# A change to a kernel

A Trainium2 kernel in raw Bass. Each change is traced through the code before it is run; then its result is given, and at the end why.

## The inputs

From the reference program:

~~~python
D_MODEL = 1024
BATCH = 1
SEQ = 256
DEPTH = 2
DEC_BATCH = 8
DEC_SEQ = 1
PAST_LEN = 2048
PAGE_SIZE = 128
D_MIX = D_MODEL
W_A = D_MIX // 4
G_A = 4
CONV_A = 31
W_B = D_MIX // 2
H_B = 4
DH_B = W_B // H_B
CONV_B = 4
MLSTM_CHUNK = 64
W_C = D_MIX // 4
H_C = 4
DH_C = W_C // H_C
CONV_C = 4
RG_C = 8.0
D_IN = 2 * W_A + 2 * W_B + 2 * W_C
SPLITS = [W_A, 2 * W_A, 2 * W_A + W_B, 2 * W_A + 2 * W_B, 2 * W_A + 2 * W_B + W_C]
D_FF = 11 * D_MODEL // 4
N_EXPERTS = 8
TOP_K = 2
D_FF_EXPERT = D_FF // 2
N_DENSE = (DEPTH + 1) // 2
N_MOE = DEPTH // 2
NORM_EPS = 1e-6
LN_EPS = 1e-5
kernel_name = 'hymba_conformer_mlstm_rglru_moe_step'
~~~

The reference program's inputs, by name, type and shape:

~~~text
x_prompt: float32 [1, 256, 1024]
x_sample: float32 [8, 1, 1024]
state_conv_a: float32 [2, 8, 30, 256]
state_conv_b: float32 [2, 8, 3, 512]
state_mlstm_C: float32 [2, 8, 4, 128, 128]
state_mlstm_n: float32 [2, 8, 4, 128]
state_mlstm_m: float32 [2, 8, 4]
state_conv_c: float32 [2, 8, 3, 256]
state_rglru_h: float32 [2, 8, 256]
norm_mix_g: float32 [2, 1024]
w_in: float32 [2, 1024, 2048]
conv_a_w: float32 [2, 31, 256]
conv_a_b: float32 [2, 256]
ln_a_g: float32 [2, 256]
ln_a_b: float32 [2, 256]
conv_b_w: float32 [2, 4, 512]
conv_b_b: float32 [2, 512]
w_q: float32 [2, 4, 128, 128]
w_k: float32 [2, 4, 128, 128]
w_v: float32 [2, 4, 128, 128]
w_ig: float32 [2, 1536, 4]
b_ig: float32 [2, 4]
w_fg: float32 [2, 1536, 4]
b_fg: float32 [2, 4]
gn_b_g: float32 [2, 512]
skip_b: float32 [2, 512]
conv_c_w: float32 [2, 4, 256]
conv_c_b: float32 [2, 256]
w_ra: float32 [2, 4, 64, 64]
b_ra: float32 [2, 256]
w_ix: float32 [2, 4, 64, 64]
b_ix: float32 [2, 256]
lam: float32 [2, 256]
w_out: float32 [2, 1024, 1024]
norm_ffn_g: float32 [2, 1024]
w_gate: float32 [1, 1024, 2816]
w_up: float32 [1, 1024, 2816]
w_down: float32 [1, 2816, 1024]
w_router: float32 [1, 1024, 8]
b_router: float32 [1, 8]
we_gate: float32 [1, 8, 1024, 1408]
we_up: float32 [1, 8, 1024, 1408]
we_down: float32 [1, 8, 1408, 1024]
norm_final_g: float32 [1024]
~~~

## The kernel

This version passes the check below. Parts that the changes do not touch are left out, as marked.

~~~python
from contextlib import ExitStack
import numpy as np
import concourse.bass as bass
from concourse import mybir
F32, F32R, BF16 = mybir.dt.float32, mybir.dt.float32r, mybir.dt.bfloat16
I32, U32 = mybir.dt.int32, mybir.dt.uint32
ALU, ACT, AX = mybir.AluOpType, mybir.ActivationFunctionType, mybir.AxisListType
P = 128
D = 1024
KT = D // P
TP, NB = 256, 8
T = TP + NB
TILES = [(0, P), (P, P), (TP, NB)]
DEPTH = 2
CA, CB, CC = 31, 4, 4
H = 4
# ... lines 17 to 19 left out
EPS, LN_EPS = 1e-6, 1e-5
UNIT = 2048
NRAW, NHI = 6, 3
PB = 512
# ... lines 24 to 46 left out
UNITS = [(n, l, c0, w, ks) for n, l, c0, w, units in GROUPS for ks in units]
# ... lines 48 to 50 left out
FIRST_UNIT = [sum(len(g[4]) for g in GROUPS[:i]) for i in range(len(GROUPS) + 1)]
# ... lines 52 to 54 left out
def freed(g, half=None):
    half = half_of(g) if half is None else half
    return sum(half_of(i) == half for i in range(g + 1))
# ... lines 58 to 62 left out
EU = expert_units()
# ... lines 64 to 68 left out
COLS0 = 272
# ... lines 70 to 75 stand in the diff
    with ctx:
        def sem(name):
            return ctx.enter_context(nc.semaphore(name))
        def sb(name, shape, dt=F32, where=ctx):
            return where.enter_context(nc.sbuf_tensor(name, shape, dt))
# ... lines 81 to 85 left out
        nhi = sb("nhi", [P, KT, T], F32R)
        nlo = sb("nlo", [P, KT, T], F32R)
        ident = sb("ident", [P, P])
        ones = sb("ones", [P, P])
        gmean = sb("gmean", [P, P])
# ... lines 91 to 106 left out
        before = sb("before", [P, P], BF16)
        ones16 = sb("ones16", [P, P], BF16)
# ... lines 109 to 115 stand in the diff
        apad = sb("apad", [P, 2, 30 + T], where=mix)
        ac = sb("ac", [P, 2, T], where=mix)
        sga = sb("sga", [P, 2, T], where=mix)
        xbp = sb("xbp", [P, H, 3 + T], where=mix)
        cb = sb("cb", [P, H, T], where=mix)
        xcp = sb("xcp", [P, 2, 3 + T], where=mix)
        xcv = sb("xcv", [P, 2, T], where=mix)
        gg = sb("gg", [P, 2, T], where=mix)
        ra = sb("ra", [P, 2, T], where=mix)
        ix = sb("ix", [P, 2, T], where=mix)
# ... lines 126 to 140 stand in the diff
        gcol = sb("gcol", [P, H, 2], where=mix)
        gs = sb("gs", [NB, H], where=mix)
        st6 = sb("st6", [P, 3, H, 6], where=mix)
# ... lines 144 to 196 left out
        ps = ctx.enter_context(nc.psum_tensor("ps", [P, 8, PB], F32))
        raw_in = [sem(f"raw_in{i}") for i in range(NRAW)]
        hi_done, lo_done = sem("hi_done"), sem("lo_done")
        used = sem("unit_used")
        free = [sem("half0_free"), sem("half1_free")]
        S = {n: sem(n) for n in (
            "x0_in", "x1_in", "gain_in", "prm_in", "const_done", "lam_exp", "lam_abs", "lam_done",
            "pool_step", "act_step", "dve_step",
            "norm_sq", "norm_ps", "norm_rt", "norm_hi", "norm_lo",
# ... lines 206 to 216 stand in the diff
            "row_out", "col_ps", "col_done", "zero_done", "filled", "xn_done", "xtok_done", "off_done", "sel_done", "tT_hi", "tT_lo", "scattered", "gates_done", "fin_gain",
# ... lines 218 to 229 left out
        def B_(l, r, i, n=1):
            c = l * RB + r
            return prmB[:, i, c:c + n]
# ... lines 233 to 236 left out
        def bank(b, w=PB, p=P):
            return ps[0:p, b, 0:w]
        def token_rows(j, half, m):
# ... lines 240 to 248 stand in the diff
        wt = E[:, :, :].rearrange("p a b -> p (a b)").rearrange("p (j h i) -> p j h i", j=3, h=H)
        block = ctx.enter_context(nc.Block())
        @block.sync
        def _(sp):
# ... lines 253 to 256 left out
            def mixer_weights(l):
                if l > 0:
                    sp.wait_ge(free[0], freed(18))
                    sp.wait_ge(free[1], freed(19))
# ... lines 261 to 303 left out
        def _(pe):
# ... lines 305 to 309 left out
            def route_logits(half):
                if half == 0:
                    pe.wait_ge(S["router_w"], 1)
                pe.wait_ge(free[half], freed(24 + half))
# ... lines 314 to 317 left out
            def route_turns(half):
                pe.wait_ge(free[half], freed(24 + half))
                for j, (t0, m) in enumerate(TILES):
                    for k in range(4):
                        last = pe.transpose(ps[0:m, (4 if half else 1) + j, k * P:(k + 1) * P], xT[:, 4 * half + k, t0:t0 + m], ident[:, :])
                last.then_inc(S["tT_ps"], 1)
# ... lines 324 to 330 stand in the diff
                if before_it is not None:
                    pe.wait_ge(S["norm_rt"], before_it + 1)
                half = half_of(G)
                if freed(G) > 1:
                    pe.wait_ge(free[half], freed(G) - 1)
                for j in range(len(ks)) if units is None else units:
                    u = FIRST_UNIT[G] + j
                    if n is not None:
                        pe.wait_ge(S["norm_hi"], 2 * n + j + 1)
# ... lines 340 to 346 stand in the diff
                            first, end = (j, k) == (0, 0), (j, k) == (len(ks) - 1, len(ks[j]) - 1)
# ... lines 348 to 354 stand in the diff
                        norm(n)
            def conv(b, i, weights, src, state):
                o = bank(b + i, T)
# ... lines 358 to 362 left out
            def gate_weights(l):
                pe.wait_ge(S["mix_w"], 16 * MIX_DMAS * (l + 1))
                pe.wait_ge(S["wk_scaled"], l + 1)
                pe.wait_ge(free[1], freed(20 * l + 1))
# ... lines 367 to 429 left out
            def sample_queries(l, heads_):
# ... lines 431 to 435 left out
                else:
                    pe.wait_ge(S["nq_out"], 2 * l + 1)
# ... lines 438 to 443 left out
            def mixer_scores(l):
                pe.wait_ge(S["E_done"], l + 1)
                pe.wait_ge(S["dec_done"], l + 1)
# ... lines 447 to 463 stand in the diff
                    o = slice((h % 2) * (P + 1), (h % 2 + 1) * (P + 1))
                    pe.matmul(ps[:, 4 + h // 2, o], E[:, h, 0:P], v1[:, 0, h, :], start=True, stop=True)
# ... lines 466 to 469 left out
                last.then_inc(S["num_ps"], 1)
            def mixer_turn_back(l):
                pe.wait_ge(S["h_norm"], l + 1)
                ht = E[:, :, :].rearrange("p a b -> p (a b)").rearrange("p (t c) -> p t c", t=3)
                for h in range(H):
                    for j, (t0, n) in enumerate(TILES):
# ... lines 476 to 498 stand in the diff
                mixer_broadcast(l)
                mixer_keys_turned(l)
# ... lines 501 to 518 stand in the diff
                    group(20 * l + g, nhi, nlo)
                group(20 * l + 2, nhi, nlo, (0,))
                gate_weights(l)
# ... lines 522 to 534 stand in the diff
                if l == 0:
                    for g in range(12):
                        group(6 + g, nhi, nlo)
# ... lines 538 to 564 left out
            def expert(it):
# ... lines 566 to 568 left out
                def into_hidden(c, b):
                    _, g, k0, kt, w = EU[c]
                    ready(c)
                    hi, lo = unit(whi, c, kt, w), unit(low, c, kt, w)
# ... lines 573 to 577 left out
                def down(c):
                    _, g, k0, kt, w = EU[c]
                    ready(c)
                    hi, lo = unit(whi, c, kt, w), unit(low, c, kt, w)
# ... lines 582 to 595 left out
                first = isinstance(it, int) and it == 0
# ... lines 597 to 652 left out
        def _(act):
            steps = [0]
            def step(ins):
                steps[0] += 1
                ins.then_inc(S["act_step"], 1)
            def settle():
                act.wait_ge(S["act_step"], steps[0])
# ... lines 660 to 662 left out
            def hi(u):
                n = UNITS[u][3] * len(UNITS[u][4])
                act.wait_ge(raw_in[u % NRAW], landed(u))
                if u >= NHI:
                    act.wait_ge(used, u - NHI + 1)
                act.activation(whi[:, u % NHI, 0:n], raw[:, u % NRAW, 0:n], ACT.Copy).then_inc(hi_done, 1)
# ... lines 669 to 687 left out
            def layer(l):
                U = FIRST_UNIT[20 * l]
# ... lines 690 to 711 left out
                act.activation(wk, wk, ACT.Copy, scale=float(P) ** -0.5).then_inc(S["wk_scaled"], 1)
# ... lines 713 to 717 left out
                act.activation(gw[:, :, :, 0:H], ps[:, 7, FOLD0:FOLD0 + 4 * H * H].rearrange("p (c g x) -> p c g x", c=2 * H, g=2),
                               ACT.Copy).then_inc(S["gw_done"], 1)
                act.wait_ge(S["cb_ps"], l + 1)
                for i in range(H):
                    last = act.activation(cb[:, i, :], bank(4 + i, T), ACT.Silu, bias=B_(l, 4, i))
# ... lines 723 to 728 stand in the diff
                act.wait_ge(S["gate_f"], 3 * l + 2)
                step(act.activation(rows[:, 2, :], rows[:, 2, :], ACT.Exp, scale=-1.0))
                settle()
                act.activation(rows[:, 2, :], rows[:, 2, :], ACT.Ln, bias=1.0).then_inc(S["gate_ln"], 1)
                act.wait_ge(S["k_ps"], l + 1)
                act.activation(kT[:, :, :], ps[:, 4:8, 0:T], ACT.Copy, scale=float(P) ** -0.5).then_inc(S["k_out"], 1)
                act.wait_ge(S["v_ps"], l + 1)
                act.activation(vT[:, :, :], ps[:, 0:4, 0:T], ACT.Copy).then_inc(S["v_out"], 1)
                act.wait_ge(S["ri_ps"], l + 1)
                for i in range(2):
                    act.activation(ra[:, i, :], bank(4 + i, T), ACT.Sigmoid, bias=C_(l, 5, i)).then_inc(S["ri_done"], 1)
                for i in range(2):
                    act.activation(ix[:, i, :], bank(6 + i, T), ACT.Sigmoid, bias=C_(l, 6, i)).then_inc(S["ri_done"], 1)
# ... lines 742 to 746 left out
                for i in range(2):
                    act.activation(tmp[:, i, :], ra[:, i, :], ACT.Tanh, scale=c8[:, 1, i, l:l + 1]).then_inc(S["rg_act"], 1)
                act.wait_ge(S["rg_act"], 4 * l + 2)
                for i in range(2):
                    act.activation(ra[:, i, :], ra[:, i, :], ACT.Exp, scale=c8[:, 0, i, l:l + 1]).then_inc(S["rg_act"], 1)
                act.wait_ge(S["ct_dve"], 3 * (l + 1))
                act.activation(cols[:, 0:2, 2, :], cols[:, 0:2, 1, :], ACT.Exp, scale=-1.0).then_inc(S["em_done"], 1)
                act.activation(cols[0:NB, 2, 2, :], cols[0:NB, 2, 1, :], ACT.Exp, scale=-1.0).then_inc(S["em_done"], 1)
                act.activation(gs[:, :], cols[0:NB, 2, 0, :], ACT.Exp).then_inc(S["em_done"], 1)
                act.activation(gk[:, 1, :], gk[:, 0, :], ACT.Exp).then_inc(S["em_done"], 1)
                act.wait_ge(S["R_dve"], 3 * (l + 1))
                act.activation(dec[:, :, 0, :], ps[:, 0:4, TP:T], ACT.Exp).then_inc(S["dec_done"], 1)
                for h in range(H):
                    act.activation(E[:, h, 0:TP], E[:, h, 0:TP], ACT.Exp, bias=cols[:, 0, 0, h:h + 1])
# ... lines 761 to 812 stand in the diff
            hi(13)
# ... lines 814 to 818 left out
            for g in range(6):
# ... lines 820 to 822 left out
                act.wait_ge(free[0], freed(6 + 2 * g))
# ... lines 824 to 831 left out
            def expert_hi(it, c):
                _, g, k0, kt, w = EU[c]
# ... lines 834 to 866 left out
            def expert(it):
                first = isinstance(it, int) and it == 0
                def h_(c):
                    if not (first and c < 3):
                        expert_hi(it, c)
# ... lines 872 to 894 left out
                for c in range(10, 15):
                    h_(c)
# ... lines 897 to 904 stand in the diff
# ... lines 905 to 927 left out
        def _(dve):
            steps = [0]
            def step(ins):
                steps[0] += 1
                ins.then_inc(S["dve_step"], 1)
            def settle(back=0):
                dve.wait_ge(S["dve_step"], steps[0] - back)
            def lo(u):
                _, _, _, w, ks = UNITS[u]
                dve.wait_ge(hi_done, u + 1)
                split_low(dve, u, slice(0, len(ks) * w)).then_inc(lo_done, 1)
# ... lines 939 to 1024 left out
            def layer(l):
                U = FIRST_UNIT[20 * l]
# ... lines 1027 to 1034 left out
                lo(U + 3)
                if l == 0:
                    parameters_out()
# ... lines 1038 to 1044 stand in the diff
                dve.wait_ge(S["sga_done"], l + 1)
                dve.wait_ge(free[0], freed(20 * l))
                dve.tensor_tensor(apad[:, :, 30:30 + T], apad[:, :, 30:30 + T], sga[:, :, :], ALU.mult).then_inc(S["apad_done"], 1)
                lo(U + 4)
                lo(U + 5)
                dve.wait_ge(used, U + 4)
                scaled(xbp[:, :, 3:3 + T], 4, 4).then_inc(free[1], 1)
                dve.wait_ge(S["apad_done"], l + 1)
                samples_conv_a(l).then_inc(S["conv_a_done"], 1)
                tmp, sq = rg_temp(0), rg_temp(1)
                def conv_a_taps(part):
                    first, end = TAPS[part:part + 2]
# ... lines 1057 to 1112 left out
                dve.wait_ge(S["nq_out"], 2 * l + 1)
                dve.wait_ge(S["em_done"], 4 * (l + 1))
                eye = ident[0:NB, 0:NB].rearrange("p (o b) -> p o b", o=1).to_broadcast([NB, H, NB])
# ... lines 1116 to 1129 stand in the diff
                settle()
# ... lines 1131 to 1133 left out
                    step(dve.tensor_tensor_scan(xcv[:, i, 0:TP], ra[:, i, 0:TP], ix[:, i, 0:TP], 0.0, ALU.mult, ALU.add))
# ... lines 1135 to 1154 stand in the diff
                    n = TILES[j][1]
                    if j == 2:
                        den, dst = nq[:, :, P], inv[0:n, j, :]
# ... lines 1158 to 1185 left out
                for j, (_, n) in enumerate(TILES):
                    for h in range(H):
# ... lines 1188 to 1240 stand in the diff
                dve.tensor_tensor(xT[:, 4:8, :], xT[:, 4:8, :], ps[:, 4:8, 0:T], ALU.add).then_inc(free[1], 1)
            def expert_lo(it, c):
                _, g, k0, kt, w = EU[c]
                dve.wait_ge(hi_done, it * NU + ND + c + 1)
                split_low(dve, c, slice(0, kt * w)).then_inc(lo_done, 1)
# ... lines 1246 to 1368 left out
            def expert(it):
                first = isinstance(it, int) and it == 0
                def l_(c):
                    if not (first and c < 3):
                        expert_lo(it, c)
# ... lines 1374 to 1379 left out
                def f_low(g, b):
                    w = FGW[g]
                    dve.wait_ge(S["fhi_done"], it * 3 + g + 1)
                    dve.tensor_tensor(flo[:, g % 2, 0:w // P, :], bank(b, w).rearrange("p (k c) -> p k c", k=w // P),
                                      fhi[:, g % 2, 0:w // P, :].bitcast(F32), ALU.subtract).then_inc(S["flo_done"], 1)
# ... lines 1385 to 1393 left out
                for c in range(11, 15):
                    l_(c)
# ... lines 1396 to 1403 stand in the diff
            with dve.Fori(1, NE) as e:
# ... lines 1405 to 1429 left out
        def _(pool):
            steps = [0]
            def step(ins):
                steps[0] += 1
                ins.then_inc(S["pool_step"], 1)
            def settle(back=0):
                pool.wait_ge(S["pool_step"], steps[0] - back)
# ... lines 1437 to 1449 left out
            step(pool.affine_select(out=tri[:, 0, :], in_=tri[:, 0, :], compare_op=ALU.is_ge, fill=NEG, base=0,
# ... lines 1451 to 1456 stand in the diff
            pool.dma_start(brt[:, :], a["b_router"]).then_inc(S["router_in"], 16)
# ... lines 1458 to 1463 left out
            def layer(l):
                if l == 1:
                    pool.wait_ge(free[0], freed(18))
                    pool.wait_ge(free[1], freed(19))
                pool.memset(apad[:, :, 0:30], 0.0).then_inc(S["pads"], 1)
                pool.memset(xbp[:, :, 0:3], 0.0).then_inc(S["pads"], 1)
                pool.memset(xcp[:, :, 0:3], 0.0).then_inc(S["pads"], 1)
# ... lines 1471 to 1476 stand in the diff
                pool.dma_start(Cs[:, :, :, :], a["state_c"][l]).then_inc(S["cs_in"], 16)
# ... lines 1478 to 1482 left out
                pool.memset(v1[:, :, :, P:P + 1], 1.0).then_inc(S["v1_ones"], 1)
                pool.wait_ge(S["q_out"], l + 1)
# ... lines 1485 to 1515 stand in the diff
            layer(0)
# ... lines 1517 to 1522 left out
            for b in range(0, BLOCKS, 5):
                pool.dma_start(xs[b:b + 5].rearrange("b p c -> p b c"), zero[:, :, :].to_broadcast([P, 5, D])).then_inc(S["filled"], 16)
# ... lines 1525 to 1597 left out
    for u, (name, l, c0, w, ks) in enumerate(UNITS):
# ... lines 1599 to 1610 left out
def returned(r):
    channels = lambda t: np.moveaxis(t, (1, 2), (3, 2)).reshape(DEPTH, t.shape[3], -1)
    new = {n: channels(r["new_" + n]) for n in "abch"}
    last = lambda n, w: np.concatenate([r["old_" + n], new[n][:, w - 1:, None, :]], 2)
# ... lines 1615 to 1631 left out
~~~

## The check

Each version is built for the chip and then run in the instruction-level simulator with its race detector on. The run must end, and the outputs must be finite and agree with the reference within bounds. A version can fail by a data race, a semaphore race, a deadlock, NaN or inf, wrong values, a read of memory that it has not written, or a refusal by the build. The simulator fills memory that was never written with NaN and refuses most reads of bytes that still belong to an earlier tile. The race detector takes semaphore waits and drains, with what follows from them, as order. Queue order serves between TensorE's matmuls and transposes, except in the row-tile case below; on another engine it does not order a compute instruction's write after an earlier compute instruction's read, whatever the distance. It also counts as data races, when nothing orders them, two engines on one PSUM bank and 32-partition quadrant, reads included; two matmuls from different row tiles of one tiling mode into one bank and quadrant; and two Pool instructions in which different Q7 cores both read or both write the same 16 partitions, the cores being counted from each operand's start partition. A wait on an engine's compute instruction covers its earlier compute instructions. Most reads of SBUF or PSUM bytes last written under another tensor's name are refused, padding included.

## Change 1, to the kernel above

~~~diff
--- before.py
+++ after.py
@@ -70,6 +70,7 @@
 QK0 = 3 * (P + 1)
 FOLD0 = T
 TAPS = (0, 26, 31)
+ROUND, ROWS = (3, 3, 2), 72
 PRM_DMAS, MIX_DMAS, STORES = 5, 4, 7
 def build(nc, a, out):
     ctx = ExitStack()
@@ -109,7 +110,10 @@
         lam_t = sb("lam_t", [P, 6, 4])
         gw = sb("gw", [P, 2 * H, 2, 32])
         spare = sb("spare", [1, 8])
+        own = sb("own", [P, NB])
         mix = ExitStack()
+        with ExitStack() as early:
+            vr0 = sb("vr0", [P, 3, H, P + 2], F32R, where=early)
         qT = sb("qT", [P, H, T], where=mix)
         kT = sb("kT", [P, H, T], where=mix)
         vT = sb("vT", [P, H, T], where=mix)
@@ -126,15 +130,21 @@
         with ExitStack() as early:
             diag = sb("diag", [P, 16, P], where=early)
         ktok = sb("ktok", [P, 3, H * P], where=mix)
+        with ExitStack() as early:
+            vr1 = sb("vr1", [P, 3, H, P + 2], F32R, where=early)
         v1 = sb("v1", [P, 3, H, P + 1], where=mix)
         E = sb("E", [P, H, 384], where=mix)
         Cs = sb("Cs", [P, H, NB, P + 1], where=mix)
         Cp = sb("Cp", [P, H, P + 1], where=mix)
+        with ExitStack() as early:
+            ks = sb("ks", [P, H * P], F32R, where=early)
+            vs = sb("vs", [P, H, P + 2], F32R, where=early)
+            lw = sb("lw", [P, 3, 4, 64], where=early)
         rows = sb("rows", [H, 7, T], where=mix)
         cols = sb("cols", [P, 3, 3, H], where=mix)
         Qm = sb("Qm", [P, H, NB, NB], where=mix)
         dec = sb("dec", [P, H, 1, NB], where=mix)
-        gsm = sb("gsm", [NB, H, NB], where=mix)
+        lv = sb("lv", [P, 3, 4], where=mix)
         vg = sb("vg", [P, H, 2, P + 1], where=mix)
         qk = sb("qk", [NB, H, NB], where=mix)
         gk = sb("gk", [NB, 3, H], where=mix)
@@ -206,11 +216,11 @@
             "pads", "copied", "mix_w", "ga_in", "sga_done", "apad_done", "gg_in", "gg_done", "sz_done",
             "diag_b", "cb_ps", "cb_done", "xcv_done", "v1_ones", "conv_a_done",
             "fold_ps", "gw_done", "wk_scaled", "gw_zero", "ri_ps", "ri_done", "rg_act", "rg_dve", "rg_sqrt", "rg_done",
-            "lna_ps", "lna_xm", "lna_sq", "lna_rt", "lna_inv", "lna_done",
+            "lna_ps", "lna_xm", "lna_sq", "lna_rt", "lna_inv", "lna_wide", "lna_done",
             "q_ps", "k_ps", "v_ps", "q_out", "k_out", "v_out", "g_ps", "gate_f", "gate_ln", "rows_done",
             "kt_ps", "vt_ps", "ktok_done", "v1_done", "ct_dve", "em_done", "R_ps", "R_dve", "E_done", "dec_done",
             "s_ps", "P_done", "gcol_done", "vg_done", "cp_ps", "cp_out", "nq_ps", "nq_out", "num_ps", "var_done", "sd_done", "h_norm", "hT_ps", "sk_done",
-            "cs_in", "gsm_done", "Vm_done", "outer_ps", "cs_new", "cs_out", "Qm_done",
+            "cs_in", "split_hi", "split_lo", "spread", "cs_dec", "outer_ps", "cs_new", "cs_out", "Qm_done",
             "y_f32", "yb_done", "y_hi", "y_lo", "stored", "y_stored",
             "silu_done", "hhi_done", "hlo_done",
             "moe_const", "router_in", "router_w", "lg_ps", "top_done", "gate_exp", "route_done", "rk_ps", "rounds", "tT_ps", "ms_done",
@@ -240,9 +250,10 @@
             return bank((4 if half else 1) + j, PB, m)
         def rg_temp(k):
             return wq[:, :, :, :].rearrange("p a b c -> p (a b c)")[:, 2 * T * k:2 * T * (k + 1)].rearrange("p (i t) -> p i t", i=2)
-        def value_rows(h):
-            t = (kT, qT)[h % 2][0:NB, :, :].rearrange("p a b -> p (a b)")
-            return t[:, 0:NB * (P + 1)]
+        def spread_rows(r):
+            return (vr0, vr1, vr0)[r][0:ROWS, 0:ROUND[r], :, :]
+        def round_of(r):
+            return slice(3 * r, 3 * r + ROUND[r])
         def block_of(t, b):
             return t[bass.ds(b, 1)].rearrange("b p c -> p (b c)")
         nq = Cp[0:NB, :, :]
@@ -324,7 +335,7 @@
             def split_ready(u):
                 pe.wait_ge(hi_done, u + 1)
                 pe.wait_ge(lo_done, u + 1)
-            def group(G, xhi, xlo, units=None):
+            def group(G, xhi, xlo, units=None, tiles=None):
                 _, l, c0, w, ks = GROUPS[G]
                 n = {0: 0, 6: 1, 20: 2}.get(G)
                 before_it = {1: 0, 7: 1, 21: 2}.get(G)
@@ -340,7 +351,7 @@
                         pe.wait_ge(S["norm_lo"], 2 * n + j + 1)
                     split_ready(u)
                     hi, lo = unit(whi, u, len(ks[j]), w), unit(low, u, len(ks[j]), w)
-                    for i in range(w // P):
+                    for i in range(w // P) if tiles is None else tiles:
                         o = bank(4 * half + i, T)
                         for k, kx in enumerate(ks[j]):
                             c = slice(i * P, (i + 1) * P)
@@ -348,7 +359,8 @@
                             pe.matmul(o, hi[:, k, c], xhi[:, kx, :], start=first, stop=False)
                             pe.matmul(o, hi[:, k, c], xlo[:, kx, :], start=False, stop=False)
                             last = pe.matmul(o, lo[:, k, c], xhi[:, kx, :], start=False, stop=end)
-                    last.then_inc(used, 1)
+                    if tiles is None or tiles[-1] == w // P - 1:
+                        last.then_inc(used, 1)
                     if n is not None and j == 0:
                         if G > 0:
                             pe.wait_ge(free[1], freed(G, 1))
@@ -447,17 +459,31 @@
                 for h in range(H):
                     pe.matmul(ps[:, h, 0:TP], kT[:, h, 0:P], qT[:, h, 0:TP], start=True, stop=True)
                     pe.matmul(ps[:, h, TP:384], kT[:, h, P:TP], qT[:, h, P:TP], start=True, stop=True).then_inc(S["s_ps"], 1)
-            def lna(l, step):
-                if step == 0:
-                    pe.wait_ge(S["conv_a_done"], 3 * (l + 1))
-                    pe.wait_ge(S["v1_done"], 3 * (l + 1))
-                else:
-                    pe.wait_ge(S["lna_sq"], l + 1)
+            def lna_mean(l):
+                pe.wait_ge(S["conv_a_done"], 3 * (l + 1))
+                pe.wait_ge(S["v1_done"], 3 * l + 2)
                 for i in range(2):
-                    last = pe.matmul(bank(4 + i, T), gmean[:, :], (ac if step == 0 else sga)[:, i, :], start=True, stop=True)
+                    last = pe.matmul(bank(4 + i, T), gmean[:, :], ac[:, i, :], start=True, stop=True)
+                last.then_inc(S["lna_ps"], 1)
+            def lna_variance(l):
+                pe.wait_ge(S["lna_sq"], l + 1)
+                pe.wait_ge(S["P_done"], l + 1)
+                for j, (t0, n) in enumerate(TILES):
+                    for i in range(2):
+                        c = 4 * j + 2 * i
+                        last = pe.matmul(ps[0:n, j // 2, c:c + 2], sga[:, i, t0:t0 + n], gmean[:, 0:P:64],
+                                         start=(j != 1 and i == 0), stop=(j > 0 and i == 1))
+                last.then_inc(S["lna_ps"], 1)
+            def lna_back(l):
+                pe.wait_ge(S["lna_wide"], 2 * (l + 1))
+                for i in range(2):
+                    for j, (t0, n) in enumerate(TILES):
+                        w = lw[0:n, j, 2 * i:2 * i + 2, :].rearrange("p g c -> p (g c)")
+                        last = pe.matmul(ps[:, 2 + i, t0:t0 + n], w, ident[0:n, 0:n], start=True, stop=True)
                 last.then_inc(S["lna_ps"], 1)
             def mixer_numerator(l):
-                pe.wait_ge(S["lna_rt"], l + 1)
+                pe.wait_ge(S["lna_xm"], l + 1)
+                pe.wait_ge(S["v1_done"], 3 * (l + 1))
                 pe.wait_ge(S["nq_out"], 2 * (l + 1))
                 pe.wait_ge(S["P_done"], l + 1)
                 for h in range(H):
@@ -476,23 +502,25 @@
                         last = pe.transpose(ps[:, 4 + h, t0:t0 + n], ht[0:n, j, h * P:(h + 1) * P], ident[0:n, 0:n])
                 last.then_inc(S["hT_ps"], 1)
             def mixer_prompt_state(l):
-                pe.wait_ge(free[0], freed(20 * l + 3))
                 pe.wait_ge(S["vg_done"], l + 1)
                 for h in range(H):
-                    pe.matmul(ps[:, h, 0:P + 1], ktok[:, 0, h * P:(h + 1) * P], vg[:, h, 0, :], start=True, stop=False)
-                    last = pe.matmul(ps[:, h, 0:P + 1], ktok[:, 1, h * P:(h + 1) * P], vg[:, h, 1, :], start=False, stop=True)
+                    o = ps[:, 4 + h, T:T + P + 1]
+                    pe.matmul(o, ktok[:, 0, h * P:(h + 1) * P], vg[:, h, 0, :], start=True, stop=False)
+                    last = pe.matmul(o, ktok[:, 1, h * P:(h + 1) * P], vg[:, h, 1, :], start=False, stop=True)
                 last.then_inc(S["cp_ps"], 1)
-            def mixer_samples(l):
-                pe.wait_ge(S["cp_out"], l + 1)
-                for h in range(H):
-                    pe.wait_ge(S["Vm_done"], 4 * l + h + 1)
-                    for j in range(3):
-                        n = 12 * l + 3 * h + j
-                        if 3 * h + j >= 4:
-                            pe.wait_ge(S["cs_new"], n - 3)
-                        w = (3 if j < 2 else 2) * (P + 1)
-                        pe.matmul(ps[:, (3 * h + j) % 4, 0:w], ktok[0:NB, 2, h * P:(h + 1) * P],
-                                  value_rows(h)[:, 3 * j * (P + 1):3 * j * (P + 1) + w], start=True, stop=True).then_inc(S["outer_ps"], 1)
+            def sample_outers(l, r, b):
+                pe.wait_ge(S["spread"], 3 * l + r + 1)
+                pe.wait_ge(S["split_lo"], 2 * (l + 1))
+                if r == 0:
+                    pe.wait_ge(S["cp_out"], l + 1)
+                    pe.wait_ge(S["yb_done"], l + 1)
+                elif r == 1:
+                    pe.wait_ge(S["cs_new"], 3 * l + 1)
+                else:
+                    pe.wait_ge(free[0], freed(20 * l + 4))
+                for h in range(H):
+                    last = pe.matmul(bank(b + h, ROUND[r] * (P + 2)), ks[0:ROWS, h * P:(h + 1) * P], spread_rows(r)[:, :, h, :], start=True, stop=True)
+                last.then_inc(S["outer_ps"], 1)
             def mixers(l):
                 mixer_gates(l)
                 mixer_products(l)
@@ -501,18 +529,29 @@
                 sample_queries(l, (0, 1, 2))
                 mixer_values_turned(l)
                 mixer_scores(l)
-                lna(l, 0)
+                lna_mean(l)
                 sample_queries(l, (3,))
-                lna(l, 1)
+                lna_variance(l)
                 mixer_numerator(l)
-                group(20 * l + 3, nhi, nlo)
+                lna_back(l)
+                group(20 * l + 3, nhi, nlo, (0,), (0, 1))
+                pe.wait_ge(S["lna_done"], l + 1)
+                group(20 * l + 3, nhi, nlo, (0,), (2, 3))
+                group(20 * l + 3, nhi, nlo, (1,))
                 mixer_turn_back(l)
                 mixer_prompt_state(l)
-                mixer_samples(l)
                 pe.wait_ge(S["y_hi"], 3 * l + 2)
                 pe.wait_ge(S["y_lo"], 3 * l + 2)
-                pe.wait_ge(S["cs_new"], 12 * (l + 1))
                 group(20 * l + 4, nhi, nlo, (0,))
+                sample_outers(l, 0, 4)
+                pe.wait_ge(S["y_hi"], 3 * (l + 1))
+                pe.wait_ge(S["y_lo"], 3 * (l + 1))
+                group(20 * l + 4, nhi, nlo, (1,), (0, 1))
+                sample_outers(l, 1, 4)
+                group(20 * l + 4, nhi, nlo, (1,), (2, 3))
+                pe.wait_ge(S["cs_new"], 3 * l + 2)
+                group(20 * l + 5, nhi, nlo, (0,))
+                sample_outers(l, 2, 0)
             pe.wait_ge(S["const_done"], 2)
             for l in range(DEPTH):
                 for g in range(2):
@@ -522,13 +561,11 @@
                 conv_b(l)
                 group(20 * l + 2, nhi, nlo, (1,))
                 mixers(l)
-                pe.wait_ge(S["y_hi"], 3 * (l + 1))
-                pe.wait_ge(S["y_lo"], 3 * (l + 1))
-                group(20 * l + 4, nhi, nlo, (1,))
                 if l == 0:
-                    group(5, nhi, nlo)
+                    group(5, nhi, nlo, (1,))
+                    pe.wait_ge(S["cs_new"], 3)
                 else:
-                    group(25, nhi, nlo, (0,))
+                    pe.wait_ge(S["cs_new"], 6)
                     route_logits(0)
                     route_turns(0)
                     group(25, nhi, nlo, (1,))
@@ -723,6 +760,7 @@
                 last.then_inc(S["cb_done"], 1)
                 hi(U + 6)
                 act.wait_ge(S["g_ps"], l + 1)
+                act.wait_ge(S["pads"], 8 * (l + 1))
                 act.activation(rows[:, 1, :], ps[32:32 + H, 4, 0:T], ACT.Identity, bias=bg[:, l, 1:2]).then_inc(S["gate_f"], 1)
                 act.activation(rows[:, 2, :], ps[32:32 + H, 4, 0:T], ACT.Abs, bias=bg[:, l, 1:2]).then_inc(S["gate_f"], 1)
                 act.activation(rows[:, 0, :], ps[0:H, 4, 0:T], ACT.Identity, bias=bg[:, l, 0:1]).then_inc(S["gate_f"], 1)
@@ -761,52 +799,92 @@
                     last = act.activation(E[:, h, TP:384], E[:, h, TP:384], ACT.Exp, bias=cols[:, 1, 0, h:h + 1])
                 last.then_inc(S["E_done"], 1)
                 act.wait_ge(S["nq_ps"], 2 * l + 1)
-                act.activation(nq[:, 0:3, :], ps[0:NB, 7, 0:QK0].rearrange("p (h c) -> p h c", h=3), ACT.Copy)
+                act.wait_ge(S["em_done"], 4 * (l + 1))
+                for h in range(3):
+                    act.activation(nq[:, h, :], ps[0:NB, 7, h * (P + 1):(h + 1) * (P + 1)], ACT.Copy, scale=gk[:, 1, h:h + 1])
                 act.activation(qk[:, :, :], ps[0:NB, 7, QK0:QK0 + H * NB].rearrange("p (h b) -> p h b", h=H), ACT.Copy).then_inc(S["nq_out"], 1)
                 act.wait_ge(S["v1_ones"], l + 1)
                 act.wait_ge(S["vt_ps"], l + 1)
-                for j, (_, n) in enumerate(TILES):
-                    act.activation(v1[0:n, j, :, 0:P], ps[0:n, 4 + j, :].rearrange("p (h c) -> p h c", h=H), ACT.Copy).then_inc(S["v1_done"], 1)
+                for j in range(2):
+                    act.activation(v1[:, j, :, 0:P], ps[:, 4 + j, :].rearrange("p (h c) -> p h c", h=H), ACT.Copy).then_inc(S["v1_done"], 1)
+                act.activation(v1[0:NB, 2, :, P], gs[:, :], ACT.Copy)
+                for h in range(H):
+                    last = act.activation(v1[0:NB, 2, h, 0:P], ps[0:NB, 6, h * P:(h + 1) * P], ACT.Copy, scale=gs[:, h:h + 1])
+                last.then_inc(S["v1_done"], 1)
                 act.wait_ge(S["rg_dve"], l + 1)
                 act.activation(tmp, tmp, ACT.Sqrt).then_inc(S["rg_sqrt"], 1)
                 act.wait_ge(S["lna_xm"], l + 1)
                 act.activation(sga[:, :, :], ac[:, :, :], ACT.Square).then_inc(S["lna_sq"], 1)
                 hi(U + 7)
                 act.wait_ge(S["nq_ps"], 2 * l + 2)
-                act.activation(nq[:, 3, :], ps[0:NB, 7, 0:P + 1], ACT.Copy).then_inc(S["nq_out"], 1)
-                act.wait_ge(S["lna_ps"], 2 * (l + 1))
-                act.activation(sga[:, :, :], ps[:, 4:6, 0:T], ACT.Sqrt, bias=LN_EPS).then_inc(S["lna_rt"], 1)
+                act.activation(nq[:, 3, :], ps[0:NB, 7, 0:P + 1], ACT.Copy, scale=gk[:, 1, 3:4]).then_inc(S["nq_out"], 1)
+                act.wait_ge(S["lna_ps"], 3 * l + 2)
+                act.activation(lv[:, 0:2, :], ps[:, 0, 0:8].rearrange("p (j c) -> p j c", j=2), ACT.Sqrt, bias=LN_EPS).then_inc(S["lna_rt"], 1)
+                act.activation(lv[0:NB, 2, :], ps[0:NB, 1, 8:12], ACT.Sqrt, bias=LN_EPS).then_inc(S["lna_rt"], 1)
+                act.wait_ge(S["R_ps"], l + 1)
+                act.activation(vs[0:NB, :, P + 1], v1[0:NB, 2, :, P], ACT.Copy)
+                act.activation(vs[0:NB, :, 0:P + 1], v1[0:NB, 2, :, :], ACT.Copy).then_inc(S["split_hi"], 1)
+                act.activation(ks[0:NB, :], ktok[0:NB, 2, :], ACT.Copy).then_inc(S["split_hi"], 1)
+                for j, (m, n) in enumerate(((2, P), (1, NB))):
+                    act.wait_ge(S["lna_inv"], 2 * l + j + 1)
+                    planes = slice(2 * j, 2 * j + m)
+                    act.activation(lw[0:n, planes, :, :], lv[0:n, planes, :].rearrange("p j (c o) -> p j c o", o=1).to_broadcast([n, m, 4, 64]), ACT.Copy).then_inc(S["lna_wide"], 1)
                 act.wait_ge(S["gcol_done"], l + 1)
                 act.wait_ge(S["v1_done"], 3 * (l + 1))
                 for h in range(H):
                     for c in range(2):
                         last = act.activation(vg[:, h, c, :], v1[:, c, h, :], ACT.Copy, scale=gcol[:, h, c:c + 1])
                 last.then_inc(S["vg_done"], 1)
+                act.activation(vs[64:64 + NB, :, 0:P + 1], v1[0:NB, 2, :, :], ACT.Copy).then_inc(S["split_hi"], 1)
+                act.activation(ks[32:32 + NB, :], ktok[0:NB, 2, :], ACT.Copy).then_inc(S["split_hi"], 1)
+                hi(U + 8)
+                def spread(r):
+                    for b in range(ROUND[r]):
+                        last = act.activation(spread_rows(r)[:, b, :, :], vs[0:ROWS, :, :].bitcast(F32), ACT.Copy, scale=own[0:ROWS, 3 * r + b:3 * r + b + 1])
+                    last.then_inc(S["spread"], 1)
+                def decay(r, heads_):
+                    for h in heads_:
+                        for b in range(3 * r, 3 * r + ROUND[r]):
+                            last = act.activation(Cs[:, h, b, :], Cs[:, h, b, :], ACT.Copy, scale=dec[:, h, 0, b:b + 1])
+                    if heads_[-1] == H - 1:
+                        last.then_inc(S["cs_dec"], 1)
+                act.wait_ge(S["s_ps"], 4 * (l + 1))
+                act.wait_ge(S["Qm_done"], 4 * (l + 1))
+                act.wait_ge(S["split_hi"], 4 * (l + 1))
+                act.wait_ge(S["split_lo"], 2 * l + 1)
+                spread(0)
+                decay(0, (0, 1))
                 act.wait_ge(S["var_done"], l + 1)
                 act.activation(hr[:, :, :], hr[:, :, :], ACT.Sqrt, bias=LN_EPS).then_inc(S["sd_done"], 1)
                 act.wait_ge(S["gg_in"], l + 1)
                 act.activation(gg[:, :, :], gg[:, :, :], ACT.Gelu_apprx_tanh).then_inc(S["gg_done"], 1)
-                for h in range(H):
-                    last = act.activation(cb[:, h, :], cb[:, h, :], ACT.Copy, scale=B_(l, 6, h))
-                last.then_inc(S["sk_done"], 1)
-                act.wait_ge(free[0], freed(20 * l + 3))
-                act.activation(vT[:, :, :], vT[:, :, :], ACT.Sigmoid).then_inc(S["sz_done"], 1)
-                act.wait_ge(S["cp_ps"], l + 1)
-                act.activation(Cp[:, :, :], ps[:, 0:4, 0:P + 1], ACT.Copy).then_inc(S["cp_out"], 1)
                 act.wait_ge(S["lna_done"], l + 1)
                 for i in range(2):
                     last = act.activation(ac[:, i, :], ac[:, i, :], ACT.Silu, scale=A_(l, 32, i), bias=A_(l, 33, i))
                 last.then_inc(S["y_f32"], 1)
+                for h in range(H):
+                    last = act.activation(cb[:, h, :], cb[:, h, :], ACT.Copy, scale=B_(l, 6, h))
+                last.then_inc(S["sk_done"], 1)
+                act.wait_ge(used, U + 8)
                 act.wait_ge(S["y_f32"], l + 1)
-                act.wait_ge(used, U + 8)
                 act.activation(nhi[:, 0:2, :], ac[:, :, :], ACT.Copy).then_inc(S["y_hi"], 1)
                 act.wait_ge(S["rg_done"], l + 1)
                 act.activation(nhi[:, 6:8, :], gg[:, :, :], ACT.Copy).then_inc(S["y_hi"], 1)
+                hi(U + 9)
+                act.wait_ge(free[0], freed(20 * l + 3))
+                act.activation(vT[:, :, :], vT[:, :, :], ACT.Sigmoid).then_inc(S["sz_done"], 1)
+                act.wait_ge(S["cp_ps"], l + 1)
+                act.wait_ge(S["h_norm"], l + 1)
+                act.activation(Cp[:, :, :], ps[:, 4:8, T:T + P + 1], ACT.Copy).then_inc(S["cp_out"], 1)
+                decay(0, (2, 3))
                 act.wait_ge(S["yb_done"], l + 1)
                 act.activation(nhi[:, 2:6, :], cb[:, :, :], ACT.Copy).then_inc(S["y_hi"], 1)
-                hi(U + 8)
-                hi(U + 9)
+                spread(1)
+                decay(1, (0, 1, 2, 3))
                 hi(U + 10)
+                decay(2, (0, 1, 2, 3))
+                act.wait_ge(S["outer_ps"], 3 * l + 1)
+                spread(2)
                 hi(U + 11)
             layer(0)
             hi(12)
@@ -897,8 +975,8 @@
                 f_high(1, 7)
                 silu(2, 11)
                 h_(15)
+                h_(16)
                 f_high(2, 2)
-                h_(16)
                 h_(17)
                 if not first:
                     act.wait_ge(S["y_out"], it * 16)
@@ -1038,7 +1116,7 @@
                 dve.wait_ge(used, U + 2)
                 if l == 1:
                     conv_b_diagonals(l)
-                dve.wait_ge(S["pads"], 6 * l + 3)
+                dve.wait_ge(S["pads"], 8 * l + 3)
                 settle()
                 scaled(sga[:, :, :], 2, 2).then_inc(S["ga_in"], 1)
                 scaled(apad[:, :, 30:30 + T], 0, 2).then_inc(free[0], 1)
@@ -1116,14 +1194,12 @@
                 step(dve.tensor_tensor(qk[:, :, :], qk[:, :, :], eye, ALU.mult))
                 settle()
                 step(dve.tensor_reduce(gk[:, 2, :], qk[:, :, :], AX.X, ALU.add))
-                settle()
-                step(dve.tensor_tensor(gk[:, 2, :], gk[:, 2, :], gs[:, :], ALU.mult))
                 dve.wait_ge(S["gcol_done"], l + 1)
                 for h in range(H):
                     dve.wait_ge(S["s_ps"], 4 * l + h + 1)
                     last = dve.tensor_tensor(E[:, h, :], E[:, h, :], ps[:, h, 0:384], ALU.mult)
                 last.then_inc(S["P_done"], 1)
-                dve.wait_ge(S["lna_ps"], 2 * l + 1)
+                dve.wait_ge(S["lna_ps"], 3 * l + 1)
                 dve.tensor_tensor(ac[:, :, :], ac[:, :, :], ps[:, 4:6, 0:T], ALU.subtract).then_inc(S["lna_xm"], 1)
                 dve.wait_ge(S["rg_sqrt"], l + 1)
                 step(dve.tensor_tensor(ix[:, :, :], ix[:, :, :], tmp, ALU.mult))
@@ -1135,20 +1211,27 @@
                 settle(2)
                 step(dve.tensor_tensor(xcv[:, :, TP:T], xcv[:, :, TP:T], ix[:, :, TP:T], ALU.add))
                 lo(U + 7)
+                for k in range(2):
+                    dve.wait_ge(S["lna_rt"], 2 * l + k + 1)
+                    v = lv[:, 0:2, :] if k == 0 else lv[0:NB, 2, :]
+                    dve.reciprocal(v, v).then_inc(S["lna_inv"], 1)
                 dve.wait_ge(S["nq_out"], 2 * (l + 1))
-                for h in range(H):
-                    step(dve.tensor_scalar(nq[:, h, :], nq[:, h, :], gk[:, 1, h:h + 1], None, ALU.mult))
                 dve.wait_ge(S["v1_done"], 3 * (l + 1))
-                settle(3)
-                for h in range(H):
-                    settle(3)
+                settle()
+                for h in range(H):
                     step(dve.scalar_tensor_tensor(nq[:, h, :], v1[0:NB, 2, h, :], gk[:, 2, h:h + 1], nq[:, h, :], ALU.mult, ALU.add))
+                dve.wait_ge(S["split_hi"], 4 * l + 1)
+                dve.tensor_tensor(vs[32:32 + NB, :, 0:P + 1], v1[0:NB, 2, :, :], vs[0:NB, :, 0:P + 1].bitcast(F32), ALU.subtract).then_inc(S["split_lo"], 1)
+                dve.wait_ge(S["split_hi"], 4 * l + 2)
+                dve.tensor_tensor(ks[64:64 + NB, :], ktok[0:NB, 2, :], ks[0:NB, :].bitcast(F32), ALU.subtract).then_inc(S["split_lo"], 1)
+                dve.wait_ge(S["lna_ps"], 3 * (l + 1))
+                dve.tensor_tensor(ac[:, :, :], ac[:, :, :], ps[:, 2:4, 0:T], ALU.mult).then_inc(S["lna_done"], 1)
                 ht = E[:, :, :].rearrange("p h c -> p (h c)").rearrange("p (t c) -> p t c", t=3)
                 def numerators(j, h):
                     if j == 2:
                         return nq[:, h, :]
                     return ps[:, 4 + 2 * j + h // 2, (h % 2) * (P + 1):(h % 2 + 1) * (P + 1)]
-                dve.wait_ge(S["pads"], 6 * (l + 1))
+                dve.wait_ge(S["pads"], 8 * (l + 1))
                 settle()
                 dve.wait_ge(S["num_ps"], l + 1)
                 for j in (2, 0, 1):
@@ -1188,53 +1271,48 @@
                         last = dve.tensor_scalar(ht[0:n, j, h * P:(h + 1) * P], numerators(j, h)[:, 0:P], mv[0:n, j, h, 0:1], hr[0:n, j, h:h + 1],
                                                  ALU.subtract, ALU.mult)
                 last.then_inc(S["h_norm"], 1)
-                dve.wait_ge(S["lna_rt"], l + 1)
-                dve.reciprocal(sga[:, :, :], sga[:, :, :]).then_inc(S["lna_inv"], 1)
                 dve.wait_ge(S["gg_done"], l + 1)
                 dve.tensor_tensor(gg[:, :, :], gg[:, :, :], xcv[:, :, :], ALU.mult).then_inc(S["rg_done"], 1)
+                lo(U + 8)
                 dve.wait_ge(used, U + 8)
                 dve.wait_ge(S["v_out"], l + 1)
                 scaled(vT[:, :, :], 0, 4).then_inc(free[0], 1)
-                dve.wait_ge(S["hT_ps"], l + 1)
-                dve.wait_ge(S["sk_done"], l + 1)
-                for h in range(H):
-                    step(dve.scalar_tensor_tensor(cb[:, h, :], bank(4 + h, T), B_(l, 5, h), cb[:, h, :], ALU.mult, ALU.add))
-                settle()
-                dve.wait_ge(S["sz_done"], l + 1)
-                dve.tensor_tensor(cb[:, :, :], cb[:, :, :], vT[:, :, :], ALU.mult).then_inc(S["yb_done"], 1)
                 dve.wait_ge(S["y_hi"], 3 * l + 1)
                 dve.tensor_tensor(nlo[:, 0:2, :], ac[:, :, :], nhi[:, 0:2, :].bitcast(F32), ALU.subtract).then_inc(S["y_lo"], 1)
                 dve.wait_ge(S["y_hi"], 3 * l + 2)
                 dve.tensor_tensor(nlo[:, 6:8, :], gg[:, :, :], nhi[:, 6:8, :].bitcast(F32), ALU.subtract).then_inc(S["y_lo"], 1)
-                def sample_states(first, end):
-                    for n in range(first, end):
-                        h, j = n // 3, n % 3
-                        dve.wait_ge(S["outer_ps"], 12 * l + n + 1)
-                        for b in range(3 * j, min(3 * j + 3, NB)):
-                            o = (b % 3) * (P + 1)
-                            last = dve.scalar_tensor_tensor(Cs[:, h, b, :], Cs[:, h, b, :], dec[:, h, 0, b:b + 1], ps[:, n % 4, o:o + P + 1],
-                                                            ALU.mult, ALU.add)
-                        last.then_inc(S["cs_new"], 1)
-                sample_states(0, 4)
+                lo(U + 9)
+                dve.wait_ge(S["hT_ps"], l + 1)
+                dve.wait_ge(S["cp_ps"], l + 1)
+                dve.wait_ge(S["sk_done"], l + 1)
+                for h in range(H):
+                    step(dve.scalar_tensor_tensor(cb[:, h, :], bank(4 + h, T), B_(l, 5, h), cb[:, h, :], ALU.mult, ALU.add))
+                settle()
+                dve.wait_ge(S["sz_done"], l + 1)
+                dve.tensor_tensor(cb[:, :, :], cb[:, :, :], vT[:, :, :], ALU.mult).then_inc(S["yb_done"], 1)
                 dve.wait_ge(S["y_hi"], 3 * l + 3)
                 dve.tensor_tensor(nlo[:, 2:6, :], cb[:, :, :], nhi[:, 2:6, :].bitcast(F32), ALU.subtract).then_inc(S["y_lo"], 1)
-                lo(U + 8)
-                sample_states(4, 8)
-                lo(U + 9)
-                sample_states(8, 12)
+                def sample_states(r, b):
+                    dve.wait_ge(S["cs_dec"], 3 * l + r + 1)
+                    dve.wait_ge(S["outer_ps"], 3 * l + r + 1)
+                    new = ps[:, b:b + H, 0:ROUND[r] * (P + 2)].rearrange("p h (b c) -> p h b c", b=ROUND[r])[:, :, :, 0:P + 1]
+                    dve.tensor_tensor(Cs[:, :, round_of(r), :], Cs[:, :, round_of(r), :], new, ALU.add).then_inc(S["cs_new"], 1)
+                sample_states(0, 4)
                 lo(U + 10)
+                sample_states(1, 4)
                 lo(U + 11)
                 dve.wait_ge(used, U + 10)
                 dve.tensor_tensor(xT[:, 0:4, :], xT[:, 0:4, :], ps[:, 0:4, 0:T], ALU.add).then_inc(free[0], 1)
                 if l == 0:
                     lo(12)
+                    sample_states(2, 0)
                     lo(13)
                 else:
                     expert_lo(0, 0)
+                    sample_states(2, 0)
                     expert_lo(0, 1)
                     dve.wait_ge(S["moe_const"], 5)
                     dve.wait_ge(S["stored"], 16 * STORES * DEPTH)
-                    dve.wait_ge(S["cs_out"], 16 * DEPTH)
                     dve.wait_ge(S["tT_ps"], 1)
                     token_statistics(0)
                 dve.wait_ge(used, U + 12)
@@ -1396,8 +1474,8 @@
                 f_low(1, 7)
                 product(2, 13)
                 l_(15)
+                l_(16)
                 f_low(2, 2)
-                l_(16)
                 l_(17)
                 turned_low(it + 1)
             expert(0)
@@ -1451,6 +1529,10 @@
                                     pattern=[[1, P]], channel_multiplier=-1))
             step(pool.affine_select(out=eye8[:, :, :], in_=eye8[:, :, :], compare_op=ALU.not_equal, fill=1.0, base=0,
                                     pattern=[[1, NB], [-1, NB]], channel_multiplier=0))
+            settle()
+            step(pool.tensor_tensor(own[:, :], ident[:, 0:NB], ident[:, 32:32 + NB], ALU.add))
+            settle()
+            step(pool.tensor_tensor(own[:, :], own[:, :], ident[:, 64:64 + NB], ALU.add))
             settle()
             pool.memset(rstd[:, 0, 0:1], 0.0).then_inc(S["const_done"], 1)
             pool.dma_start(wrt[:, :, :], a["w_route"]).then_inc(S["router_in"], 16)
@@ -1471,6 +1553,8 @@
                 pool.memset(hr[:, :, :], 1.0).then_inc(S["pads"], 1)
                 pool.memset(mv[:, :, :, :], 1.0).then_inc(S["pads"], 1)
                 pool.memset(inv[:, :, :], 1.0).then_inc(S["pads"], 1)
+                pool.memset(ks[0:ROWS, :].bitcast(F32), 0.0).then_inc(S["pads"], 1)
+                pool.memset(vs[0:ROWS, :, :].bitcast(F32), 0.0).then_inc(S["pads"], 1)
                 if l == 0:
                     pool.memset(gw[:, :, :, :], 0.0).then_inc(S["gw_zero"], 1)
                 pool.wait_ge(S["apad_done"], l + 1)
@@ -1485,31 +1569,13 @@
                 for h in range(H):
                     qs = qT[:, h, TP:T].rearrange("p (o b) -> p o b", o=1).to_broadcast([P, NB, NB])
                     pool.tensor_tensor(Qm[:, h, :, :], qs, eye8[:, :, :], ALU.mult).then_inc(S["Qm_done"], 1)
-                pool.wait_ge(S["em_done"], 4 * (l + 1))
-                pool.tensor_tensor(gsm[:, :, :], ident[0:NB, 0:NB].rearrange("p (o b) -> p o b", o=1).to_broadcast([NB, H, NB]),
-                                   gs[:, :].rearrange("p (h o) -> p h o", o=1).to_broadcast([NB, H, NB]), ALU.mult).then_inc(S["gsm_done"], 1)
-                pool.wait_ge(S["gsm_done"], l + 1)
-                pool.wait_ge(S["v1_done"], 3 * (l + 1))
-                pool.wait_ge(S["num_ps"], l + 1)
-                pool.wait_ge(S["Qm_done"], 4 * (l + 1))
-                pool.wait_ge(S["ktok_done"], 3 * (l + 1))
-                for h in range(H):
-                    if h == 2:
-                        pool.wait_ge(S["lna_inv"], l + 1)
-                        pool.tensor_tensor(ac[:, :, :], ac[:, :, :], sga[:, :, :], ALU.mult).then_inc(S["lna_done"], 1)
-                    if h >= 2:
-                        pool.wait_ge(S["outer_ps"], 12 * l + 3 * (h - 1))
-                    pool.tensor_tensor(value_rows(h).rearrange("p (b c) -> p b c", b=NB),
-                                       v1[0:NB, 2, h, :].rearrange("p (o c) -> p o c", o=1).to_broadcast([NB, NB, P + 1]),
-                                       gsm[:, h, :].rearrange("p (b o) -> p b o", o=1).to_broadcast([NB, NB, P + 1]),
-                                       ALU.mult).then_inc(S["Vm_done"], 1)
                 pool.wait_ge(S["cp_out"], l + 1)
                 pool.dma_start(out["new_p"][l], Cp[:, :, :]).then_inc(S["stored"], 16)
                 pool.dma_start(out["m_p"][l], cols[P - 1:P, 1, 1, :]).then_inc(S["stored"], 16)
                 pool.dma_start(out["m_s"][l], cols[0:NB, 2, 1, :]).then_inc(S["stored"], 16)
                 pool.wait_ge(S["rg_done"], l + 1)
                 pool.dma_start(out["new_h"][l], xcv[:, :, 255:264]).then_inc(S["stored"], 16)
-                pool.wait_ge(S["cs_new"], 12 * (l + 1))
+                pool.wait_ge(S["cs_new"], 3 * (l + 1))
                 pool.dma_start(out["new_s"][l], Cs[:, :, :, :]).then_inc(S["cs_out"], 16)
                 pool.wait_ge(S["stored"], 16 * STORES * (l + 1))
                 pool.wait_ge(S["cs_out"], 16 * (l + 1))
~~~

### Trace

1. Hunks in order.
- Constants `ROUND`, `ROWS`.
- SBUF: `own`; overlaid `vr0` (over qT/kT), `vr1` (over v1/E), `ks`, `vs`, `lw` (over rows); `lv` replaces `gsm`.
- Semaphores: `lna_wide`, `split_hi`, `split_lo`, `spread`, `cs_dec` come; `gsm_done`, `Vm_done` go.
- Helpers: `value_rows` becomes `spread_rows`/`round_of`; `group` gains `tiles`.
- PE: `lna` becomes `lna_mean` (banks 4, 5), `lna_variance` (banks 0, 1), `lna_back` (banks 2, 3). The prompt state moves from banks 0-3 to banks 4-7, columns 264:393. The outers become three rounds with K=72. The calls of groups 3, 4 and 5 are split, and the outers go between them.
- ACT: scaled `nq` and `v1`, the hi parts, `lw`, spreads, decays, and Cp read from banks 4-7.
- DVE: `pads` 8 per layer, `lv` reciprocals, low parts, `lna_done`, whole-round state adds; its `cs_out` wait goes.
- Expert: `h_(16)` and `l_(16)` move before `f_low`/`f_high` of group 2.
- Pool: `own`, two memsets, old Vm work removed, `cs_new` at 3 per layer.

2. Overlay `vr0`: 3\*4\*130\*4 = 6240 bytes, over qT (4224) and the start of kT. Are qT/kT still read when `spread(0)` writes? ACT waits `s_ps` 4(l+1) and `Qm_done` 4(l+1), which cover the score matmuls and Pool's Qm reads. Round 2 reuses vr0 after `act.wait_ge(S["outer_ps"], 3 * l + 1)`. Both closed.

3. Overlay `vr1`: 6240 bytes against v1's 6192, so it reaches into E. `spread(1)` follows ACT's `yb_done` wait. DVE issued that after `hT_ps`, so the transposes out of E and the numerators are done. ACT's own reads of v1 (vg, vs) are covered by `cp_ps`, behind `vg_done`, and by `split_hi` 4(l+1). No hole here. Layer 1's v1 memset on Pool follows `cs_new` 3, hence `outer_ps` 2.

4. Overlay `ks` 2048 + `vs` 2080 + `lw` 3072 = 7200 bytes, inside rows (7392). Pool's zeros come first: ACT waits `pads` 8(l+1) before `rows[:, 1, :]`. The pads count is apad, xbp, xcp, hr, mv, inv, ks, vs = 8, so DVE's `8 * l + 3` and `8 * (l + 1)` agree. Rows dirties partitions 0-3 only, and `ks[0:NB]` and `vs[0:NB]`, column 129 included, are rewritten over them. Partitions 8-31 and 40-63 keep the zeros. Writes under the new names follow ACT's `R_ps` wait. Every byte that the matmul with K=72 reads has a writer under its own name.

5. Does ACT read v1 plane 2 for `vs` too early after its own write? The `v1_done` wait comes later. But `lna_variance` waits `lna_sq`, an ACT instruction issued after those v1 writes, and ACT then waits `lna_ps` 3l+2. A wait on an engine's compute instruction covers its earlier compute instructions, so the order holds.

6. Split arithmetic: rows 0-7 hold hi times hi, rows 32-39 k hi times v low, rows 64-71 k low times v hi. `own` is the sum of three ident slices, one at b, 32+b and 64+b. The v1 rows already carry gs, and `gk[:, 2]` lost its gs factor to match. Operand starts 0, 32, 64 are quadrant starts, and DVE's two SBUF inputs both start at 0. Values agree.

7. `lna_variance` flags: j=0 i=0 starts bank 0, and i=1 and j=1 land on cleared columns 2:8. j=2 starts bank 1 at columns 8:12. The Trainium skill's PSUM page says that a non-first matmul overwrites where the bit is clear, so the values are right. `lna_back` fills banks 2, 3 while group 3's first call takes tiles 0, 1 in banks 0, 1. Tiles 2, 3 wait `lna_done`, DVE's read of banks 2:4. ACT's reads of banks 0, 1 precede `lna_wide`, which `lna_back` awaits. Clean.

8. `used` with `tiles`: group 3 unit 0 is called with (0,1), no increment, then (2,3), `tiles[-1] == 3`, one increment. Unit 1 makes it U+8, as `used, U + 8` expects.

9. Deadlock walk, l=0. ACT goes `lna_rt`, `split_hi` 2, then `lna_inv`. DVE gives `lna_inv` after `lna_rt`, then needs `nq_out` 2 and `split_hi` 1, 2, all earlier on ACT. PE's `lna_back` gets `lna_wide` 2. Later, `hi(U+9)` needs used U+7 after ACT has passed used U+8, and `hi(U+11)` needs used U+9, given by group 4 unit 0. Outer round 0 needs `spread` 1, `cp_out`, `yb_done`; round 1 needs `cs_new` 1; round 2 needs free[0] from DVE's xT add. No cycle shows.

10. The moved prompt state. PE: `o = ps[:, 4 + h, T:T + P + 1]`, right after `mixer_turn_back` wrote `ps[:, 4 + h, t0:t0 + n]`. Banks 4-7 now hold two results: hT in columns 0:264 for DVE, and the state in 264:393 for ACT. PE against DVE is ordered, since DVE waits `hT_ps` and also `cp_ps` before reading.

11. Who orders the two readers of banks 4-7?
- ACT: `wait_ge(S["cp_ps"], l + 1)`, `wait_ge(S["h_norm"], l + 1)`, then `act.activation(Cp[:, :, :], ps[:, 4:8, T:T + P + 1], ACT.Copy).then_inc(S["cp_out"], 1)`, on all 128 partitions.
- DVE: waits `hT_ps`, `cp_ps`, `sk_done`, then four `scalar_tensor_tensor(cb[:, h, :], bank(4 + h, T), ...)`, h=0..3, also on 128 partitions.

12. Can DVE's reads be after ACT's copy? DVE's waits on ACT before them are `sk_done`, `y_hi` 3l+2 and `hi_done` for U+9, all issued by ACT before the Cp copy. `sz_done` comes before the copy too, and is awaited only after the reads. No DVE wait on `cp_out` stands there; PE's `sample_outers` and Pool hold it.

13. Can ACT's copy be after DVE's reads? The last DVE events that ACT has awaited are `h_norm` and free[0] from the vT scaling, both earlier than the cb loop. `yb_done` is awaited after the copy. Via PE, `cp_ps` is given before DVE's loop starts. Neither direction is ordered: `cp_ps` releases both engines on the same four banks and quadrants. The columns differ, but the PSUM page counts ScalarE read with VectorE read on one bank and quadrant as a collision even at disjoint columns. Before the change the state sat in banks 0-3, away from the cb loop.

14. Remaining places. `decay` writes Cs after ACT's `nq_ps` 2l+2 wait, so PE's sample queries are over, and dec is covered through `s_ps`. `cs_dec` and `outer_ps` guard each add. The dropped DVE `cs_out` wait depends on what `token_statistics` writes, which is left out. Where experts store is likewise unseen.

15. Weighing: the bank conflict of steps 11-13 lies on every schedule, in layer 0 already, with both instruction sequences fully printed. The unseen reuse of Cs's bytes would come later, in layer 1. The forecast is that the race detector will report ACT's Cp copy against DVE's cb reads in PSUM banks 4-7.

Verdict before the run: it fails with a data race (chance of passing: 6 in 100).

### Result

The version failed with a data race.

~~~text
PsumBankConflict: PSUM bank conflict (core 0): DVE READ(ps) and the earlier Activation READ(ps) both use PSUM bank 4, partitions 0-31, and nothing orders them: the earlier instruction is Activation instruction #115 and engine DVE is only synchronized with Activation instructions through #113.
Prior Instruction I-5298 : ACT Activation wait:S[h_norm]>=1 out=[dt.float32@Cp_set:[[516, 128], [1, 516]]] in=[dt.float32@ps_set+2312:[[4096, 128], [512, 4], [1, 129]], 0, 1, 0] func=ActivationFunctionType.Copy  update:S[cp_out]++1
Current Instruction I-6590 : DVE TensorScalarPtr wait:S[sk_done]>=1 out=[dt.float32@cb_set:[[1056, 128], [1, 264]]] in=[dt.float32@ps_set+2048:[[4096, 128], [1, 264]], dt.float32@prmB_set+5:[[248, 128], [1, 1]], dt.float32@cb_set:[[1056, 128], [1, 264]]] op0=AluOpType.mult reverse0=False op1=AluOpType.add reverse1=False apply_transpose=False is_tensor_scalar_addr=False is_scalar_tensor_tensor=True is_tensor_tensor_scan=False negate_second_output=False  update:S[dve_step]++1
~~~

## Trying a fix

Steps 10 to 13 found it: Activation #115 is the `Cp` copy, reading bank 4 from column 264; the DVE instruction is the first `cb` read, synchronized only through #113, `hi(U + 9)`. DVE needs `cp_out`, which contains `cp_ps`.

~~~diff
--- before.py
+++ after.py
@@ -1284,5 +1284,5 @@
                 lo(U + 9)
                 dve.wait_ge(S["hT_ps"], l + 1)
-                dve.wait_ge(S["cp_ps"], l + 1)
+                dve.wait_ge(S["cp_out"], l + 1)
                 dve.wait_ge(S["sk_done"], l + 1)
                 for h in range(H):
~~~

`cp_out` puts all four `cb` reads after ACT's copy, and ACT's own `cp_ps` wait still orders PE's writes before them. Before that copy ACT needs `h_norm`, `rg_done` and the `vT` release, all given earlier by DVE, so no cycle appears. No count or space changes. The remaining risk is a hidden second fault, chiefly the dropped `cs_out` wait before `token_statistics`, whose writes are unseen, or an overlay or its float32r zeros. Chance of passing: 73 in 100.

The patched version passed the check.

The run confirms that the one wait removes the conflict and that the check meets no second fault behind it; the patched version was not run on a chip. The patch cures the fault. It gives up the overlap of ACT's state copy with DVE's first `cb` reads, which the bank rule forbids anyway, and keeps the whole change. The dropped `cs_out` wait and the overlays passed with it, though no run tested them alone.

## Why change 1 failed

The case turns on the check's rule, stated in its description, that two engines on one PSUM bank and quadrant need an order, reads included. Before the change the state lay in banks 0-3, away from the `cb` loop.

A chip could be harmed: the PSUM page measures ScalarE read against VectorE read on one bank and quadrant as `PSUM_COLLISION` with wrong data in the colliding reads, disjoint columns included. Whether these two overlap in time was not run.

The trace in hindsight. Steps 12 and 13 decided it, and they hold: they searched for a wait in each direction and found none. The recounts hold: 6240, 6192, 7200 and 7392 bytes, eight `pads`, `used` U+8. Steps 7 and 8 lean on left-out lines for the half and width of group 3. Step 14 left open the dropped `cs_out` wait and the unseen `token_statistics`; the patched version, which differs in one wait, passed, so the check finds nothing there nor in the overlays of steps 2 to 5.

To carry over. When a result is moved into spare columns of PSUM banks that another engine still reads, look for a wait that orders the two readers against each other: a shared wait on the producer does not, and disjoint columns do not help within one bank and quadrant.
